# A change to a kernel

A Trainium2 kernel in Tile. Each change is traced through the code before it is run; then its result is given, and at the end why.

## The inputs

From the reference program:

~~~python
D_MODEL = 1024
BATCH = 1
SEQ = 256
DEPTH = 2
A_HEADS = 8
A_HEAD_DIM = 64
IDX_HEADS = 8
IDX_DIM = 64
TOPK_MAX = 256
B_HEADS = 8
Q_RANK = 256
KV_RANK = 128
NOPE_DIM = 64
ROPE_DIM = 32
V_DIM = 64
ROPE_THETA = 10000.0
NUM_BUCKETS = 32
MAX_DISTANCE = 128
D_FF = 2816
CONV_WIDTH = 3
Q_BLOCK = 128
LN_EPS = 1e-5
RMS_EPS = 1e-6
DEEPNORM_ALPHA = (2 * DEPTH) ** 0.25
DEEPNORM_BETA = (8 * DEPTH) ** -0.25
A_WIDTH = A_HEADS * A_HEAD_DIM
B_WIDTH = B_HEADS * V_DIM
SPLIT_SIZES = (A_WIDTH, A_WIDTH, A_WIDTH, IDX_HEADS * IDX_DIM, IDX_DIM, IDX_HEADS,
               Q_RANK, KV_RANK, ROPE_DIM, D_MODEL, D_MODEL)
IN_WIDTH = sum(SPLIT_SIZES)
kernel_name = "hybrid_dsa_mla_convffn_deepnorm"
~~~

The reference program's inputs, by name, type and shape:

~~~text
x: float32 [1, 256, 1024]
c: float32 [1, 1024]
positions: int32 [1, 256]
rel_bias: float32 [32, 8]
w_ada: float32 [2, 1024, 6144]
b_ada: float32 [2, 6144]
w_in: float32 [2, 1024, 4584]
q_norm_g: float32 [2, 256]
w_uq: float32 [2, 256, 768]
kv_norm_g: float32 [2, 128]
w_ukv: float32 [2, 128, 1024]
w_branch_a: float32 [2, 512, 1024]
w_branch_b: float32 [2, 512, 1024]
w_out: float32 [2, 1024, 1024]
ln1_g: float32 [2, 1024]
ln1_b: float32 [2, 1024]
w_up: float32 [2, 1024, 5632]
conv_w: float32 [2, 3, 5632]
conv_b: float32 [2, 5632]
w_down: float32 [2, 2816, 1024]
ln2_g: float32 [2, 1024]
ln2_b: float32 [2, 1024]
~~~

## The kernel

This version passes the check below. Parts that the changes do not touch are left out, as marked.

~~~python
import math
from contextlib import ExitStack, nullcontext
import numpy as np
import concourse.bass as bass
import concourse.tile as tile
from concourse import mybir
F32 = mybir.dt.float32
F32R = mybir.dt.float32r
BF = mybir.dt.bfloat16
I32 = mybir.dt.int32
AF = mybir.ActivationFunctionType
OP = mybir.AluOpType
AX = mybir.AxisListType
P = 128
D = 1024
T = 256
L = 2
KD = D // P
HEADS = 8
FF = 2816
NFF = FF // P
TOPK = T // 4
ALPHA = float((2 * L) ** 0.25)
LN_EPS = 1e-5
RMS_EPS = 1e-6
NEG = -3.0e38
TAKEN = -3.4e38
BIG = 1.0e30
G1 = 12
NATIVE = 3
ADA0 = ((0,), (1,), (2,), (3,), (4,), (5,), (6,), (7,))
SIGNS = 8
AHEAD, RAW, NHI, NLO = 3, 4, 4, 4
WV = (1, 1, 2, 1, 1, 1, 1, 1)
ORD = 0
GATES = (3, 2)
OUTV = (3, 7)
KRT = 1
X0 = 2
LAG0, LAG1, LAG2 = 5, 4, 1
CUTS = {("ada", 0, 8): (1024,), ("g1", 0, 0): (512,)}
G2 = 8
UPAIRS = NFF - G2 // 2
V_BADA, V_QG, V_KVG, V_L1G, V_L1B, V_L2G, V_L2B, V_CW, V_CB = 0, 48, 50, 51, 59, 67, 75, 83, 215
VL = 259
V_R, V_RP = L * VL, L * VL + 8
NVEC = L * VL + 16
C_ID, C_TRI, C_LO, C_FRQ, C_PH, C_SG = 0, 128, 256, 257, 258, 260
NCST = 261
QA, KA, VA, IQ, IK, IW, CQ, CKV, KR, GA, GB = 0, 512, 1024, 1536, 2048, 2112, 2120, 2376, 2504, 2536, 3560
def _units():
    out = []
    def gap(w, which):
        if which in GAPS:
            w.append((("adap",) + GAPS[which], "adap", 2048))
    for l in range(L):
# ... lines 57 to 62 left out
        for i in range(2):
            w.append((("qa", l, i), "w", 2048))
        w.append((("uq", l), "w", 2048))
        w.append((("ukv", l), "w", 1024))
# ... lines 67 to 89 left out
        ada = _ada_after(l)
        for key, kind, width in w:
            out.append((key, kind, width))
            for a in ada.pop(key, ()):
                out.append((("ada",) + a, "ada", 2048))
        assert not ada, ada
    return out
GAPS = {("ln1", 0): (1, 8), ("ln2", 0): (1, 40), ("ln1", 1): (1, 44)}
def _ada_after(l):
    out = {}
    for (layer, n), key in zip(_ada_list(), ADA_AT):
        if key[1] == l:
            out.setdefault(key, []).append((layer, n, n + 1))
    return out
def _ada_list():
    r = [(0, n) for n in range(16, 48, 2)] + [(1, n) for n in range(0, 48, 2)]
    return [x for x in r if x not in GAPS.values()]
ADA_AT = [
    ("va", 0, 1), ("gb", 0, 1), ("gb", 0, 2), ("gb", 0, 2), ("gb", 0, 2), ("gb", 0, 3), ("gb", 0, 3), ("gb", 0, 3),
    ("wb", 0, 0), ("wb", 0, 0), ("wb", 0, 0), ("wb", 0, 0), ("wa", 0, 0), ("wo", 0, 0), ("wo", 0, 3), ("upp", 0, 8),
    ("dn", 0, 0, 2), ("dn", 0, 1, 0), ("dn", 0, 1, 1), ("dn", 0, 1, 1), ("dn", 0, 1, 2), ("dn", 0, 2, 0),
    ("dn", 0, 3, 0), ("g1", 1, 0), ("g1", 1, 3), ("g1", 1, 5), ("g1", 1, 7), ("ga", 1, 2), ("gb", 1, 1), ("gb", 1, 2),
    ("gb", 1, 2), ("wb", 1, 1), ("wa", 1, 0), ("wa", 1, 1), ("wo", 1, 0), ("upp", 1, 15), ("dn", 1, 2, 1),
]
def _build(nc, tc, ctx, stream, xt, cbc, ctr, posl, vecs, cst, outp, dbg=None):
    cp = ctx.enter_context(tc.tile_pool(name="cp", bufs=1))
    wp = ctx.enter_context(tc.tile_pool(name="wp", bufs=1))
    ap_ = ctx.enter_context(tc.tile_pool(name="ap", bufs=1))
    pp = ctx.enter_context(tc.tile_pool(name="pp", bufs=1, space=bass.MemoryType.PSUM))
    V, S, PE = nc.vector, nc.scalar, nc.tensor
    def big(tag, name, dt=F32, shape=(P, 4, T)):
        return ap_.tile(list(shape), dt, name=name, tag=tag)
    def bank(tag, name):
        return pp.tile([P, 512], F32, name=name, tag=tag, bufs={"mm": 3, "at": 4, "st": 1}[tag])
    pos_i = wp.tile([P, 64 + T], I32, name="pos_i", tag="cv", bufs=4)
    vec = cp.tile([P, NVEC], F32, name="vec")
    cs = cp.tile([P, NCST], F32, name="cs")
    cb = cp.tile([P, D], F32, name="cb")
    XA = cp.tile([P, KD, T], F32, name="XA")
    XB = cp.tile([P, KD, T], F32, name="XB")
    crow = XA[0:1, 0:4].rearrange("p a b -> p (a b)")
    onerow = cp.tile([1, P], F32, name="onerow")
    ct = cp.tile([P, KD], F32, name="ct")
    nc.sync.dma_start(crow, cbc)
    V.memset(onerow, 1.0)
    def vcol(l, off, n=1):
        return vec[:, l * VL + off:l * VL + off + n]
    units = _units()
    offs, items, first = [], [], {}
    o = 0
    for u, (key, kind, width) in enumerate(units):
        offs.append(o)
        o += P * width
        first[key] = len(items)
        for c in range(0, width, 1024):
            items.append((u, c, min(1024, width - c)))
    uidx = {u[0]: i for i, u in enumerate(units)}
    hf0 = {}
    raws, split = {}, {}
    state = {"dma": 0, "item": 0, "lo": None}
    mod = [cp.tile([P, 48], F32, name=f"mod{l}") for l in range(L)]
    def after(x):
        return tc.issue_after(x.ins) if x is not None else nullcontext()
    def load(upto):
        while state["dma"] <= min(upto, len(units) - 1):
            u = state["dma"]
            if units[u][0][:2] == ("g1", 0):
                k = units[u][0][2]
                k0, k1 = (0, 1) if k == 0 else (k, k + 2) if k % 2 else (0, 0)
                if k1:
                    k1 = min(k1, KD)
                    nc.sync.dma_start(XB[:, k0:k1], xt[:, k0:k1])
            if units[u][0] == ("qa", 0, 0):
                nc.sync.dma_start(ct, ctr)
                S.activation(ct, ct, AF.Silu)
# ... lines 165 to 170 left out
            t = wp.tile([P, 2048], F32, name=f"raw{u}", tag="raw", bufs=RAW)
            w = units[u][2]
            src = stream[offs[u]:offs[u] + P * w].rearrange("(p w) -> p w", w=w)
            cuts = CUTS.get(units[u][0][:3], ())
            for c, e in zip((0,) + cuts, cuts + (w,)):
                nc.sync.dma_start(t[:, c:e], src[:, c:e])
            if u == 0:
                nc.sync.dma_start(vec[:, :V_QG], vecs[:, :V_QG])
            raws[u] = t
            state["dma"] += 1
    def emit_item(i):
        u, c, n = items[i]
        key, kind, width = units[u]
        load(u)
        raw = raws[u]
        if kind == "adap":
            pass
        elif kind == "ada":
            l, j = key[1], key[2 + c // 1024]
            with after(state["lo"]):
                V.scalar_tensor_tensor(out=raw[:, c:c + D], in0=raw[:, c:c + D], scalar=1.0, in1=cb, op0=OP.mult, op1=OP.mult,
                                       accum_out=mod[l][:, j:j + 1])
            j0 = key[2]
            if key[3] != j0 + 1:
# ... lines 195 to 197 left out
        else:
            hi = wp.tile([P, 1024], F32R, name=f"hi{i}", tag="whi", bufs=NHI)
            lo = wp.tile([P, 1024], F32R, name=f"lo{i}", tag="wlo", bufs=NLO)
            if key[0] == "g1" and key[1] == 0 and c:
                n -= NATIVE * P
            cuts = tuple(x - c for x in CUTS.get(key, ()) if c < x < c + n)
            for a, e in zip((0,) + cuts, cuts + (n,)):
                S.activation(hi[:, a:e], raw[:, c + a:c + e], AF.Copy)
                x = V.tensor_sub(lo[:, a:e], raw[:, c + a:c + e], hi[:, a:e].bitcast(F32))
# ... lines 207 to 210 left out
    def gap_fill(which, after):
# ... lines 212 to 217 left out
        with tc.issue_after(after.ins):
            for k in range(KD):
                PE.matmul(b[:, :T], ct[:, k:k + 1].to_broadcast([P, P]), raw[:, k * T:(k + 1) * T],
                          start=(k == 0), stop=(k == KD - 1))
        sc = wp.tile([P, P], F32, name=f"adapx{l}{j}", tag="mt", bufs=1)
        for n in range(2):
            V.scalar_tensor_tensor(out=sc, in0=b[:, n * P:(n + 1) * P], scalar=1.0, in1=ident, op0=OP.mult, op1=OP.mult,
                                   accum_out=mod[l][:, j + n:j + n + 1])
        V.tensor_add(mod[l][:, j:j + 2], mod[l][:, j:j + 2], vcol(l, V_BADA + j, 2))
    def advance(i):
        while state["item"] <= min(i, len(items) - 1):
            emit_item(state["item"])
            state["item"] += 1
    def ahead(i, n):
        while n > 0 and i + 1 < len(items):
            i += 1
            if units[items[i][0]][1] == "w":
                n -= 1
        return i
    def get(key, part=0):
        i = first[key] + part
        advance(ahead(i, AHEAD))
        return split[i]
    def mm3(out, whl, xhl, wcol, xsl, start, stop, passes=(0, 1, 2)):
        for p in passes:
            PE.matmul(out, whl[p // 2][:, wcol], xhl[p % 2][xsl], start=start and p == 0, stop=stop and p == 2,
                      skip_group_check=True)
    load(0)
    for h in range(2):
        b = bank("at", f"cb{h}")
        PE.matmul(b, onerow, crow[:, h * 512:(h + 1) * 512], start=True, stop=True)
        S.activation(cb[:, h * 512:(h + 1) * 512], b, AF.Silu)
    load(RAW - 1)
    V.tensor_scalar_add(vcol(0, V_BADA + 8, 8), vcol(0, V_BADA + 8, 8), 1.0)
    V.tensor_scalar_add(vcol(0, V_BADA + 32, 8), vcol(0, V_BADA + 32, 8), 1.0)
    ident = cs[:, C_ID:C_ID + P]
    ones1k = cp.tile([P, P], F32, name="ones1k")
    ones256 = cp.tile([P, P], F32, name="ones256")
    identb = cp.tile([P, P], BF, name="identb")
    future = cp.tile([P, 384], F32, name="future")
    trib = cp.tile([P, P], BF, name="trib")
    rope = cp.tile([P, T], F32, name="rope")
    biast = cp.tile([P, HEADS, 384], F32, name="biast")
    def consts():
        for o in (8, 32):
            V.tensor_scalar_add(vcol(1, V_BADA + o, 8), vcol(1, V_BADA + o, 8), 1.0)
        V.memset(ones1k, 1.0 / 1024)
        V.memset(ones256, 1.0 / 256)
        V.tensor_copy(identb, ident)
        tri = cs[:, C_TRI:C_TRI + P]
        V.memset(future[:, P:2 * P], 0.0)
        for c in (0, 2 * P):
            V.tensor_scalar(future[:, c:c + P], tri, -1.0, NEG, OP.add, OP.mult)
        V.tensor_scalar(trib, tri, -1.0, BIG, OP.add, OP.mult)
    posf = wp.tile([P, 64 + T], F32, name="posf", tag="pr", bufs=5)
    def rope_table():
        ang = wp.tile([P, T], F32, name="ang", tag="pr", bufs=5)
        kk = wp.tile([P, T], F32, name="kk", tag="rsA", bufs=1)
        V.tensor_scalar_mul(ang, posf[:, 64:], cs[:, C_FRQ:C_FRQ + 1])
        V.tensor_scalar(kk, ang, 1.0 / (2 * math.pi), cs[:, C_PH + 1:C_PH + 2], OP.mult, OP.add)
        V.tensor_scalar_add(kk, kk, 12582912.0)
        V.tensor_scalar_add(kk, kk, -12582912.0)
        c1 = 6.28125
        c2 = float(np.float32(np.round((2 * math.pi - c1) * 2 ** 20) / 2 ** 20))
        c3 = float(np.float32(2 * math.pi - c1 - c2))
        for c in (c1, c2, c3):
            V.scalar_tensor_tensor(ang, kk, -c, ang, OP.mult, OP.add)
        V.tensor_scalar_add(ang, ang, cs[:, C_PH:C_PH + 1])
        V.tensor_scalar(ang, ang, 3.141592, -3.141592, OP.min, OP.max)
        S.activation(rope, ang, AF.Sin)
    dparts = [cp.tile([P, 32], BF, name=f"dp{j}") for j in range(3)]
    thr = cp.tile([P, 64], F32, name="thr")
    def bias_prep():
        V.tensor_copy(posf, pos_i)
        V.tensor_scalar(thr, posf[:, :64], cs[:, C_LO:C_LO + 1], -1.0, OP.add, OP.mult)
        V.tensor_scalar_add(thr, thr, 0.5)
        rest = cp.tile([P, HEADS], F32, name="drest")
        part = cp.tile([P, HEADS], BF, name="dpart")
        V.tensor_scalar_mul(rest, vec[:, V_R:V_R + 8], 0.5)
        V.scalar_tensor_tensor(rest, vec[:, V_RP:V_RP + 8], cs[:, C_SG:C_SG + 1], rest, OP.mult, OP.add)
        for j in range(3):
            V.memset(dparts[j], 0.0)
# ... lines 300 to 304 left out
    steps = [ap_.tile([P, 8, T], BF, name=f"step{j}", tag=t) for j, t in enumerate(("q0", "q1", "k0", "k1"))]
    steps += [ap_.tile([P, 16, P], BF, name=f"step{j + 4}", tag=t) for j, t in enumerate(("va", "vb"))]
    blocks = [0]
    def bias_rest():
        for g in range(KD * SIGNS, 64):
            bias_signs(g)
            if g % 4 == 3:
                yield
        while blocks[0] < 6:
            bias_block(blocks[0])
            blocks[0] += 1
            yield
    def bias_signs(g):
        st = steps[g // 8][:, g % 8] if g < 32 else steps[4 + (g - 32) // 16][:, g % 16]
        S.activation(st, posf[:, 64 + (0 if g < 32 else P):], AF.Sign, bias=thr[:, g:g + 1])
    def bias_block(n):
        sb, half, q = ((0, 0, 0), (0, 0, 1), (0, 1, 0), (0, 1, 1), (1, 0, 1), (1, 1, 1))[n]
        b = bank("st", f"bb{n}")
        for gl in range(16):
            g = sb * 32 + half * 16 + gl
            st = steps[g // 8][:, g % 8, q * P:(q + 1) * P] if g < 32 else steps[4 + (g - 32) // 16][:, g % 16]
            for j in range(3):
                PE.matmul(b[:, gl * 32:gl * 32 + 32], st, dparts[j], start=(gl == 0 and j == 0), stop=(j == 2),
                          skip_group_check=True)
        o = (0 if q == 0 else P) + sb * P + half * 64
        S.activation(biast[:, :, o:o + 64].rearrange("p h s -> p s h"), b.rearrange("p (s h) -> p s h", h=HEADS), AF.Copy)
    tmp_n = [0]
    def tmp(tag, shape=(P, T), dt=F32, bufs=2):
        tmp_n[0] += 1
        return wp.tile(list(shape), dt, name=f"{tag}_{tmp_n[0]}", tag=tag, bufs=bufs)
    def rsqrt(v, w):
        y = tmp("cv" if w > T else "rsA", (P, w), bufs=4 if w > T else 1)
        a = tmp("cv" if w > T else "sq", (P, w), bufs=4 if w > T else 2)
        S.activation(y, v, AF.Abs_reciprocal_sqrt)
        S.activation(a, y, AF.Square)
        V.scalar_tensor_tensor(v, a, -0.5, v, OP.mult, OP.mult)
        last = V.scalar_tensor_tensor(y, v, 1.5, y, OP.add, OP.mult)
        return y, last
    def weave(main, side, a=1, b=1):
        m = s = True
        while m or s:
            for _ in range(a):
                if m:
                    m = next(main, "end") != "end"
            for _ in range(b):
                if s:
                    s = next(side, "end") != "end"
    def run(gen):
        for _ in gen:
            pass
    hh = [None, None]
    def new_h(name):
        hh[0] = ap_.tile([P, KD, T], F32R, name=f"hh{name}", tag="hh")
        hh[1] = ap_.tile([P, KD, T], F32R, name=f"hl{name}", tag="hl")
    def kinner(key, parts, kper, nt, xhl, evict, tag="mm", name=""):
        banks = [bank(tag, f"{name}b{j}") for j in range(nt // 2)]
        for part in range(parts):
            whl = get(key, part)
            for kk in range(kper):
                k = part * kper + kk
                for n in range(nt):
                    mm3(banks[n // 2][:, (n % 2) * T:(n % 2 + 1) * T], whl, xhl,
                        slice((kk * nt + n) * P, (kk * nt + n + 1) * P), (slice(None), k),
                        start=(k == 0 and n % 2 == 0), stop=(k == parts * kper - 1))
                if kk % 2 == 1 or nt > 2:
                    yield
        for j, b in enumerate(banks):
            evict(j, b)
    def layer(l, hchunk, xres):
        new = lambda s: f"{s}{l}"
# ... lines 375 to 378 left out
        for k in range(KD):
# ... lines 380 to 383 left out
            for n, passes in [(n, (0, 2)) for n in range(G1)] + [(n, (1,)) for n in range(G1)] if k == 0 else \
                    [(n, (0, 1, 2)) for n in range(G1)]:
                whl = whl0 if n < 8 else whl1
                if l == 0 and n >= G1 - NATIVE:
                    if 0 not in passes:
                        continue
                    PE.matmul(banks[n // 2][:, (n % 2) * T:(n % 2 + 1) * T], raws[uidx[("g1", l, k)]][:, n * P:(n + 1) * P],
                              hf0[k], start=(k == 0 and n % 2 == 0), stop=(k == KD - 1), skip_group_check=True)
                    continue
                mm3(banks[n // 2][:, (n % 2) * T:(n % 2 + 1) * T], whl, hx, slice((n % 8) * P, (n % 8 + 1) * P),
                    (slice(None), k), start=(k == 0 and n % 2 == 0), stop=(k == KD - 1), passes=passes)
            if l == 0:
                if k == 0:
                    bias_prep()
                for g in range(k * SIGNS, min(64, (k + 1) * SIGNS)):
                    bias_signs(g)
                if blocks[0] < 6 and (16, 16, 32, 32, 48, 64)[blocks[0]] <= min(64, (k + 1) * SIGNS) - 2:
                    bias_block(blocks[0])
                    blocks[0] += 1
        iq = big("iq", new("iq"))
        misc = big("misc", new("misc"))
        ka = big("ka", new("ka"))
        ik2 = ap_.tile([P, T], F32, name=new("ik2"), tag="ik2")
        for j, (t, o) in enumerate(((iq, 0), (iq, 2), (misc, 0), (misc, 2), (ka, 0), (ka, 2))):
            S.activation(t[:, o:o + 2].rearrange("p a b -> p (a b)"), banks[j], AF.Copy)
        S.activation(ik2[64:128], banks[2][0:64, :T], AF.Copy)
        kx = misc[:, 0]
        qa = big("qa", new("qa"))
        va = ap_.tile([P, 2, 512], F32, name=new("va"), tag="va")
        iw8 = ap_.tile([P, 2, HEADS], F32, name=new("iw8"), tag="iw8")
        scr = ap_.tile([P, 384], F32, name=new("scr"), tag="scr")
        selm = ap_.tile([P, 384], BF, name=new("selm"), tag="selm")
        nhl = (big("g0", new("nh"), F32R), big("g1", new("nl"), F32R))
        rstd = [None]
        def main_qa():
            for i in range(2):
                def ev(j, b, i=i):
                    S.activation(qa[:, 2 * i:2 * i + 2].rearrange("p a b -> p (a b)"), b, AF.Copy, scale=0.125)
                yield from kinner(("qa", l, i), 2, 4, 2, hx, ev, name=new(f"qa{i}"))
        def side_scores():
            sq = big("g2", new("sq"))
            S.activation(sq[:, 0:3], misc[:, 1:4], AF.Square)
            b = bank("st", new("rms"))
            V.tensor_add(sq[:, 1], sq[:, 1], sq[:, 2])
            PE.matmul(b[:, :T], ones256, sq[:, 1], start=True, stop=True, skip_group_check=True)
            PE.matmul(b[:, T:], ones256, sq[:, 0], start=False, stop=True, skip_group_check=True)
            krot = tmp("pr", bufs=5)
            nc.sync.dma_start(krot[96:112], misc[80:96, 0])
            nc.sync.dma_start(krot[112:128], misc[64:80, 0])
            bt = bank("at", new("iwt"))
            for q in range(2):
                PE.transpose(bt[:, q * P:(q + 1) * P], kx[:, q * P:(q + 1) * P], ident)
            for q in range(2):
                V.tensor_scalar_mul(iw8[:, q], bt[:, q * P + 96:q * P + 96 + HEADS], float(IDXS))
            v = tmp("cv", (P, 512), bufs=4)
            V.tensor_scalar(v[:, :T], b[:, :T], 1.0, RMS_EPS, OP.mult, OP.add)
            V.tensor_scalar(v[:, T:], b[:, T:], 2.0, RMS_EPS, OP.mult, OP.add)
            rstd[0], _ = rsqrt(v, 512)
            yield
            nf = big("g3", new("nf"))
            for j in range(3):
                src = misc[:, 2 + j] if j < 2 else misc[:, 1]
                g = vcol(l, V_QG + j)
                V.scalar_tensor_tensor(nf[:, j], src, g, rstd[0][:, 0:T] if j < 2 else rstd[0][:, T:], OP.mult, OP.mult)
            S.activation(nhl[0][:, 0:3], nf[:, 0:3], AF.Copy)
            V.tensor_sub(nhl[1][:, 0:3], nf[:, 0:3], nhl[0][:, 0:3].bitcast(F32))
            t1 = tmp("rl", (P, 384))
            V.tensor_mul(t1[64:96, :T], krot[96:128], rope[96:128])
            krt = tmp("rl", (P, 384))
            V.tensor_mul(krt[64:96, :T], kx[64:96], rope[64:96])
            V.tensor_add(krt[64:96, :T], krt[64:96, :T], t1[64:96, :T])
            for half in range(2):
                for r in (64, 96):
                    src = krt[64:96, :T].unsqueeze(1).to_broadcast([32, 4, T])
                    if KRT:
                        nc.sync.dma_start(kT[half][r:r + 32], src)
                    else:
                        S.activation(kT[half][r:r + 32], src, AF.Copy)
            yield
            for t in range(HEADS // 2):
                bs = [bank("at", new(f"sc{2 * t + e}")) for e in range(2)]
                for c, keys, start in ((slice(0, P), slice(0, P), True), (slice(P, 384), slice(0, T), False)):
                    qs = slice(0, P) if start else slice(P, T)
                    for e in range(2):
                        o = 64 * e
                        PE.matmul(bs[e][:, c], iq[o:o + 64, t, qs], (kx, ik2)[e][o:o + 64, keys], start=start, stop=True,
                                  skip_group_check=True)
                for e in range(2):
                    h = 2 * t + e
                    rl = tmp("rl", (P, 384))
                    S.activation(rl, bs[e][:, :384], AF.Relu, scale=0.125)
                    prev, op = (scr, OP.add) if h else (future, OP.subtract)
                    V.scalar_tensor_tensor(scr[:, 0:P], rl[:, 0:P], iw8[:, 0, h:h + 1], prev[:, 0:P], OP.mult, op)
                    V.scalar_tensor_tensor(scr[:, P:], rl[:, P:], iw8[:, 1, h:h + 1], prev[:, P:], OP.mult, op)
                    if e == 0:
                        yield
                yield
        kT = [ap_.tile([P, 4, T], F32, name=new(f"kT{i}"), tag=f"k{i}") for i in range(2)]
        qT = [ap_.tile([P, 4, T], F32, name=new(f"qT{i}"), tag=f"q{i}") for i in range(2)]
        vb = ap_.tile([P, 2, 512], F32, name=new("vb"), tag="vb")
        def main_low():
            w0 = get(("uq", l), 0)
            w1 = get(("uq", l), 1)
            for j in range(4):
                b = bank("mm", new(f"uq{j}"))
                for hj in range(2):
                    h = 2 * j + hj
                    for k, whl in ((0, w0), (1, w1)):
                        mm3(b[:, hj * T:(hj + 1) * T], whl, nhl, slice(h * P, (h + 1) * P), (slice(None), k),
                            start=(hj == 0 and k == 0), stop=(k == 1))
                q = qT[j // 2][:, (2 * j) % 4:(2 * j) % 4 + 2]
# ... lines 495 to 499 left out
            for j in range(2):
                b = bank("mm", new(f"uk{j}"))
                for n in range(2):
                    mm3(b[:, n * T:(n + 1) * T], wk, nhl, slice((2 * j + n) * P, (2 * j + n + 1) * P), (slice(None), 2),
                        start=(n == 0), stop=True)
                bv = b.rearrange("p (a b) -> p a b", a=2)
                kv = kT[j].rearrange("p (a two) b -> p a two b", two=2)
# ... lines 507 to 509 left out
            for q in range(2):
                b = bank("mm", new(f"uv{q}"))
                sl = slice(q * P, (q + 1) * P)
                for n, (a, c) in enumerate(((0, 0), (0, 1), (1, 0))):
                    PE.matmul(b, nhl[a][:, 2, sl], wk[c][:, 512:1024], start=(n == 0), stop=(n == 2), skip_group_check=True)
                S.activation(vb[:, q], b, AF.Copy)
                yield
        def main_va():
            for i in range(2):
                b = bank("mm", new(f"va{i}"))
                for part in range(2):
                    whl = get(("va", l, i), part)
                    for kk in range(4):
                        k = part * 4 + kk
                        for q in range(2):
                            sl = slice(q * P, (q + 1) * P)
                            for n, (a, c) in enumerate(((0, 0), (0, 1), (1, 0))):
                                PE.matmul(b[:, q * T:(q + 1) * T], hx[a][:, k, sl], whl[c][:, kk * T:(kk + 1) * T],
                                          start=(k == 0 and q == 0 and n == 0), stop=(k == KD - 1 and n == 2),
                                          skip_group_check=True)
                        if kk % 2 == 1:
                            yield
                S.activation(va[:, :, i * T:(i + 1) * T], b.rearrange("p (q c) -> p q c", q=2), AF.Copy)
        gt = [None] * 4
        def main_gate(which, i0, i1):
            for i in range(i0, i1):
                slot = (0 if which == "ga" else 2) + i // 2
                if gt[slot] is None:
                    gt[slot] = big(f"g{slot}", new(f"gate{slot}"))
                def ev(j, b, i=i, slot=slot):
                    o = 2 * (i % 2)
                    S.activation(gt[slot][:, o:o + 2].rearrange("p a b -> p (a b)"), b, AF.Tanh, scale=0.5)
                yield from kinner((which, l, i), 2, 4, 2, hx, ev, name=new(f"{which}{i}"))
        def side_topk():
            for r in range(TOPK // 8):
                for sl in (slice(0, P), slice(P, 384)):
                    m8 = tmp("m8", (P, 8), bufs=4)
                    V.max(out=m8, in_=scr[:, sl])
                    V.match_replace(out=scr[:, sl], in_to_replace=m8, in_values=scr[:, sl], imm_value=TAKEN)
                yield
            V.scalar_tensor_tensor(scr, scr, -3.2e38, future, OP.is_le, OP.is_gt)
            V.tensor_scalar(selm, scr, -1.0, BIG, OP.add, OP.mult)
            yield
        def attention(kind, y):
            prob, pt = {}, {}
            vals = vb if kind == "b" else va
            ssum = tmp("ssum", (P, HEADS, 2), bufs=2)
            rsum = tmp("rsum", (P, HEADS, 2), bufs=2)
            cuts = (slice(0, P), slice(P, 384))
            yb = [None]
            def logits(t):
                bs = [bank("at", new(f"{kind}l{2 * t + e}")) for e in range(2)]
                if kind == "b":
                    for e in range(2):
                        q, k = qT[t // 2][:, (2 * t + e) % 4], kT[t // 2][:, (2 * t + e) % 4]
                        for c in (slice(0, P), slice(2 * P, 3 * P)):
                            PE.matmul(bs[e][:, c], identb, trib, start=(c.start == 0), stop=False, skip_group_check=True)
                        PE.matmul(bs[e][:, 0:P], q[:, 0:P], k[:, 0:P], start=False, stop=True, skip_group_check=True)
                        PE.matmul(bs[e][:, P:384], q[:, P:T], k, start=False, stop=True, skip_group_check=True)
                else:
                    for e in range(2):
                        PE.matmul(bs[e][:, 0:384], identb, selm, start=True, stop=False, skip_group_check=True)
                    for c, qs, keys in ((cuts[0], cuts[0], cuts[0]), (cuts[1], slice(P, T), slice(0, T))):
                        for e in range(2):
                            o = 64 * e
                            PE.matmul(bs[e][:, c], qa[o:o + 64, t, qs], ka[o:o + 64, t, keys], start=False, stop=True,
                                      skip_group_check=True)
                for e in range(2):
                    h, b = 2 * t + e, bs[e]
                    p = tmp("pr", (P, 384), bufs=5)
                    mx = tmp("mx", (P, 2), bufs=4)
                    nm = tmp("nm", (P, 2), bufs=4)
                    if kind == "b":
                        for j, sl in enumerate(cuts):
                            V.tensor_reduce(out=mx[:, j:j + 1], in_=b[:, sl], axis=AX.X, op=OP.max)
                        sc, src = float((64 + 32) ** -0.5), b
                    else:
                        for j, sl in enumerate(cuts):
                            V.tensor_tensor_reduce(out=p[:, sl], in0=b[:, sl], in1=biast[:, h, sl], scale=1.0, scalar=NEG,
                                                   op0=OP.add, op1=OP.max, accum_out=mx[:, j:j + 1])
                        sc, src = 1.0, p
                    V.tensor_scalar_mul(nm, mx, -sc)
                    for j, sl in enumerate(cuts):
                        S.activation(p[:, sl], src[:, sl], AF.Exp, bias=nm[:, j:j + 1], scale=sc,
                                     accum_out=ssum[:, h, j:j + 1])
                    prob[h] = p
            def turn(t):
                for h in (2 * t, 2 * t + 1):
                    b = bank("at", new(f"{kind}t{h}"))
                    p = prob.pop(h)
                    for j in range(3):
                        PE.transpose(b[:, j * P:(j + 1) * P], p[:, j * P:(j + 1) * P], ident)
                    pt[h] = tmp("cv", (P, 384), bufs=4)
                    S.activation(pt[h], b[:, :384], AF.Copy)
            def values(t):
                for h in (2 * t, 2 * t + 1):
                    hc = slice(h * 64, h * 64 + 64)
                    if h % 4 == 0:
                        yb[0] = bank("st", new(f"{kind}y{h}"))
                    p = pt.pop(h)
                    y0 = yb[0][:, (h % 4) * 64:(h % 4) * 64 + 64]
                    y1 = yb[0][:, T + (h % 4) * 64:T + (h % 4) * 64 + 64]
                    PE.matmul(y0, p[:, 0:P], vals[:, 0, hc], start=(h % 4 == 0), stop=True, skip_group_check=True)
                    PE.matmul(y1, p[:, P:2 * P], vals[:, 0, hc], start=False, stop=False, skip_group_check=True)
                    PE.matmul(y1, p[:, 2 * P:3 * P], vals[:, 1, hc], start=False, stop=True, skip_group_check=True)
                    if h % 4 == 3:
                        hs = slice(h - 3, h + 1)
                        V.reciprocal(rsum[:, hs], ssum[:, hs])
                        for q in range(2):
                            V.tensor_mul(
                                y[:, q, (h - 3) * 64:(h + 1) * 64].rearrange("p (a d) -> p a d", a=4),
                                yb[0][:, q * T:(q + 1) * T].rearrange("p (a d) -> p a d", a=4),
                                rsum[:, hs, q].unsqueeze(2).to_broadcast([P, 4, 64]))
            n = HEADS // 2
            for step in range(n + 2):
                if step < n:
# ... lines 626 to 631 left out
                yield
        def to_features(ytok, yhl, kind):
            for j in range(2):
                b = bank("at", new(f"{kind}f{j}"))
                for n in range(2):
                    for q in range(2):
                        f = 2 * j + n
                        PE.transpose(b[:, n * T + q * P:n * T + (q + 1) * P], ytok[:, q, f * P:(f + 1) * P], ident)
                hi = yhl[0][:, 2 * j:2 * j + 2].rearrange("p a b -> p (a b)")
                lo = yhl[1][:, 2 * j:2 * j + 2].rearrange("p a b -> p (a b)")
                S.activation(hi, b, AF.Copy)
                V.tensor_sub(lo, b, hi.bitcast(F32))
                yield
        def chain(*gens):
            for g in gens:
                yield from g
        weave(main_qa(), chain(side_scores(), bias_rest() if l == 0 else iter(())), WV[0], WV[1])
        ytb = ap_.tile([P, 2, 512], F32, name=new("ytb"), tag="iq")
# ... lines 650 to 652 left out
        yta = ap_.tile([P, 2, 512], F32, name=new("yta"), tag="vb")
        weave(main_gate("gb", GATES[1], 4), chain(to_features(ytb, ybhl, "b"), attention("a", yta)), WV[6], WV[7])
        yahl = (big("k0", new("yah"), F32R), big("k1", new("yal"), F32R))
        def ev_b(i):
            def ev(j, b):
                g = gt[2 + i][:, 2 * j:2 * j + 2].rearrange("p a b -> p (a b)")
                V.scalar_tensor_tensor(g, g, 1.0, b, OP.add, OP.mult)
            return ev
        new_h(new("g"))
        mx_ = (hh[0], hh[1])
        def ev_a(i):
            def ev(j, b):
                g = gt[i][:, 2 * j:2 * j + 2].rearrange("p a b -> p (a b)")
                g2 = gt[2 + i][:, 2 * j:2 * j + 2].rearrange("p a b -> p (a b)")
                V.scalar_tensor_tensor(g, g, 1.0, b, OP.add, OP.mult)
                V.tensor_add(g, g, g2)
                n = 4 * i + 2 * j
                hi = mx_[0][:, n:n + 2].rearrange("p a b -> p (a b)")
                lo = mx_[1][:, n:n + 2].rearrange("p a b -> p (a b)")
                S.activation(hi, g, AF.Copy)
                V.tensor_sub(lo, g, hi.bitcast(F32))
            return ev
        def main_branch(which, i, xhl, ev):
            yield from kinner((which, l, i), 2, 2, 4, xhl, ev, tag="at" if i else "mm", name=new(f"{which}{i}"))
# ... lines 677 to 682 left out
        gh = ap_.tile([P, 8], F32, name=new("gh"), tag="gh")
        V.tensor_scalar_mul(gh, mod[l][:, 16:24], 0.5)
        lnst = ln_begin(new("ln1"), gh, 0)
        for i in range(4):
            if i < 3:
                run(kinner(("wo", l, i), 2, 4, 2, mx_, lambda j, b, i=i: lnst["y"](i, b), name=new(f"wo{i}")))
            else:
                w0, w1 = get(("wo", l, i), 0), get(("wo", l, i), 1)
                for j in range(2):
                    b = bank("mm", new(f"wo3{j}"))
                    for k in range(KD):
                        mm3(b[:, :T], (w0, w1)[k // 4], mx_, slice((k % 4 * 2 + j) * P, (k % 4 * 2 + j + 1) * P),
                            (slice(None), k), start=(k == 0), stop=(k == KD - 1))
                    lnst["y"](3, b, (j,), T * j)
            if i < 3:
# ... lines 698 to 703 left out
        def h2t(i):
            c = i // 4
            if c not in h2:
                n = min(4, NFF - 4 * c)
                a, b_ = [("iq", "misc"), ("ka", "qa"), ("va", "vb"), ("q0", "q1"), ("k0", "k1"), ("g0", "g1")][c]
                h2[c] = (big(a, new(f"h2h{c}"), F32R), big(b_, new(f"h2l{c}"), F32R))
            return [t[:, i % 4] for t in h2[c]]
        def ev_up(i, b):
            t = tmp("cv", (P, 512), bufs=4)
            for half in range(2):
                c = i + NFF * half
                S.activation(t[:, half * T:(half + 1) * T], b[:, half * T:(half + 1) * T], AF.Identity,
                             scale=vcol(l, V_CW + 88 + c), bias=vcol(l, V_CB + c))
            for half in range(2):
                c = i + NFF * half
                o = half * T
                V.scalar_tensor_tensor(t[:, o + 1:o + T], b[:, o:o + T - 1], vcol(l, V_CW + 44 + c), t[:, o + 1:o + T], OP.mult, OP.add)
                V.scalar_tensor_tensor(t[:, o + 2:o + T], b[:, o:o + T - 2], vcol(l, V_CW + c), t[:, o + 2:o + T], OP.mult, OP.add)
            S.activation(t[:, :T], t[:, :T], AF.Silu)
            f = tmp("sq", (P, T), bufs=2)
            V.tensor_mul(f, t[:, :T], t[:, T:])
            hi, lo = h2t(i)
# ... lines 726 to 729 left out
        for k in range(KD):
# ... lines 731 to 733 left out
            for n, passes in [(n, (0, 2)) for n in range(G2)] + [(n, (1,)) for n in range(G2)] if k == 0 else \
                    [(n, (0, 1, 2)) for n in range(G2)]:
                mm3(banks[n // 2][:, (n % 2) * T:(n % 2 + 1) * T], whl, hx2, slice(n * P, (n + 1) * P),
                    (slice(None), k), start=(k == 0 and n % 2 == 0), stop=(k == KD - 1), passes=passes)
        queue = list(enumerate(banks))
        for i in range(UPAIRS):
            if i >= X0:
                lnst["x"](i - X0)
            run(kinner(("upp", l, i), 2, 4, 2, hx2, lambda j, b, i=i: queue.append((G2 // 2 + i, b)),
                       tag="at" if i % 7 < 3 or i % 7 == 6 else "mm", name=new(f"upp{i}")))
            while len(queue) > max(LAG0 - i // LAG1, LAG2):
                ev_up(*queue.pop(0))
        for q in queue:
            ev_up(*q)
        lnst = ln_begin(new("ln2"), mod[l][:, 40:48], 1)
        for n in range(3):
            b = bank("mm", new(f"dn{n}"))
            for c in range(3):
                for part in range(2):
                    whl = get(("dn", l, n, c), part)
                    for kk in range(4 if (c < 2 or part == 0) else 2):
                        k = c * 8 + part * 4 + kk
                        xh = h2[k // 4]
                        for j in range(2):
                            mm3(b[:, j * T:(j + 1) * T], whl, xh, slice((kk * 2 + j) * P, (kk * 2 + j + 1) * P),
                                (slice(None), k % 4), start=(k == 0 and j == 0), stop=(k == NFF - 1))
            lnst["y"](n, b)
            lnst["after"](n)
        for j in range(2):
            b = bank("mm", new(f"dn3{j}"))
            for k in range(NFF):
                whl = get(("dn", l, 3, 2 * j + k // 16), k % 16 // 8)
                mm3(b[:, :T], whl, h2[k // 4], slice(k % 8 * P, (k % 8 + 1) * P), (slice(None), k % 4),
                    start=(k == 0), stop=(k == NFF - 1))
            lnst["y"](3, b, (j,), T * j)
# ... lines 769 to 775 left out
    def ln_begin(name, gcol, which):
# ... lines 777 to 780 left out
        def bc(t, n):
            return t.unsqueeze(1).to_broadcast([P, n, T])
        def y(i, b, js=(0, 1), o=0):
            for j in js:
                n = 2 * i + j
                V.scalar_tensor_tensor(XB[:, n], b[:, j * T - o:(j + 1) * T - o], gcol[:, n:n + 1], XA[:, n], OP.mult, OP.add)
                if n == KD - 2:
                    S.activation(sqs[:, 2], XB[:, n], AF.Square)
# ... lines 789 to 791 left out
                if n == KD - 1:
# ... lines 793 to 795 left out
                    parts = [(acc[:, 0], acc[:, 2])] + ([] if which else [(XB[:, n - 1], sqs[:, 2])]) + [(XB[:, n], sqs[:, 3])]
                    for m, pair in enumerate(parts):
                        for bank_, src in zip(sums[1:], pair):
                            st["pe"] = PE.matmul(bank_[:, :T], ones1k, src, start=(m == 0), stop=(m == len(parts) - 1),
                                                 skip_group_check=True)
        def after(i):
            if i == 0:
                sums[0] = bank("at", f"{name}m")
                PE.matmul(sums[0][:, :T], ones1k, XB[:, 0], start=True, stop=True, skip_group_check=True)
                mt = tmp("mt", bufs=1)
                S.activation(mt, sums[0][:, :T], AF.Copy, scale=float(KD))
                V.tensor_sub(XA[:, 4:8], XA[:, 4:8], bc(mt, 4))
                st["mt"] = mt
# ... lines 809 to 813 left out
            if i == 2:
                S.activation(sqs[:, 0:2], XB[:, 4:6], AF.Square)
                V.tensor_add(acc[:, 0:2], acc[:, 0:2], XB[:, 4:6])
                V.tensor_add(acc[:, 2:4], acc[:, 2:4], sqs[:, 0:2])
                warm = tmp("warm", (P, 1), bufs=1)
                S.activation(warm, XB[:, 4, 0:1], AF.Abs_reciprocal_sqrt)
                f = acc.rearrange("p (a two) b -> p a two b", two=2)
# ... lines 821 to 823 left out
    def ln_end(st, l, go, bo, sc, sh):
# ... lines 825 to 827 left out
        A = B = None
        if sc is not None:
            A = ap_.tile([P, 8], F32, name=f"{name}A", tag="lnA")
            B = ap_.tile([P, 8], F32, name=f"{name}B", tag="lnB")
# ... lines 832 to 834 left out
        ag = ap_.tile([P, 8], F32, name=f"{name}ag", tag="lnag")
        ab = ap_.tile([P, 8], F32, name=f"{name}ab", tag="lnab")
# ... lines 837 to 852 left out
        def norm(k):
            if k:
                with tc.issue_after(last.ins):
                    V.tensor_sub(XB[:, k], XB[:, k], b[:, :T])
                    V.tensor_mul(XB[:, k], XB[:, k], y)
        def hchunk(k):
            norm(k)
            hf = tmp("rl", bufs=2)
            for dst in (hh[0][:, k], hf):
                if (dst is hf and k == 1) or (dst is not hf and k == 0):
                    V.tensor_scalar(dst, XB[:, k], A[:, k:k + 1], B[:, k:k + 1], OP.mult, OP.add)
                else:
                    st["hh"] = S.activation(dst, XB[:, k], AF.Identity, scale=A[:, k:k + 1], bias=B[:, k:k + 1])
            V.tensor_sub(hh[1][:, k], hf, hh[0][:, k].bitcast(F32))
        def xnew(k):
            if k < KD:
                with tc.issue_after(st["hh"].ins):
                    S.activation(XA[:, k], XB[:, k], AF.Identity, scale=ag[:, k:k + 1], bias=ab[:, k:k + 1])
# ... lines 871 to 900 left out
    def h0(k):
        hf = hf0[k] = tmp("rl", bufs=2)
        sc, sh = mod[0][:, 8 + k:9 + k], mod[0][:, k:k + 1]
        advance(first[("ada", 0, 8 + k, k)] + 1)
        V.tensor_scalar(hf, XB[:, k], sc, sh, OP.mult, OP.add)
        S.activation(hh[0][:, k], XB[:, k], AF.Identity, scale=sc, bias=sh)
        V.tensor_sub(hh[1][:, k], hf, hh[0][:, k].bitcast(F32))
        if k == KD - 1:
            consts()
            rope_table()
    def xa0(k):
        S.activation(XA[:, k], XB[:, k], AF.Copy, scale=ALPHA)
# ... lines 913 to 916 left out
IDXS = HEADS ** -0.5
def _pack(w, k0, k1, cols):
    sub = w[k0 * P:k1 * P].reshape(k1 - k0, P, -1)[:, :, cols]
    return np.ascontiguousarray(sub.transpose(1, 0, 2)).reshape(P, -1)
# ... lines 921 to 930 left out
    for key, kind, width in _units():
# ... lines 932 to 967 left out
def _host_vecs(i):
    col = lambda v: v.reshape(-1, P).T
    out = []
    for l in range(L):
        out += [col(i["b_ada"][l]), col(i["q_norm_g"][l]), col(i["kv_norm_g"][l]), col(i["ln1_g"][l]), col(i["ln1_b"][l]),
                col(i["ln2_g"][l]), col(i["ln2_b"][l])] + [col(i["conv_w"][l][j]) for j in range(3)] + [col(i["conv_b"][l])]
    rb = i["rel_bias"]
    out += [np.tile(rb, (4, 1)), np.tile(np.roll(rb, 1, axis=0), (4, 1))]
    return np.ascontiguousarray(np.concatenate(out, axis=1))
def _host_consts():
# ... lines 978 to 982 left out
    c[:, C_LO] = np.tile(np.array(lo, np.float32), 4)
# ... lines 984 to 992 left out
def _arrays(inputs):
    i = {k: np.asarray(v) for k, v in inputs.items()}
    pos = i["positions"][0]
    posl = np.concatenate([np.repeat(pos.reshape(64, 4).T, 32, axis=0), np.tile(pos, (P, 1))], axis=1)
# ... lines 997 to 1005 left out
def kernel(**inputs):
    import concourse.bacc as bacc
    from concourse.bass_utils import run_bass_kernel_spmd
    nc = bacc.Bacc("TRN2", target_bir_lowering=False, num_devices=1)
    arrays = _arrays(inputs)
    args = [nc.dram_tensor(n, a.shape, mybir.dt.from_np(a.dtype), kind="ExternalInput").ap() for n, a in arrays.items()]
    out = nc.dram_tensor("out", (P, KD, T), F32, kind="ExternalOutput").ap()
    with tile.TileContext(nc) as tc, ExitStack() as ctx:
        _build(nc, tc, ctx, *args, out)
    r = run_bass_kernel_spmd(nc, [arrays], core_ids=[0])
    o = r.results[0]["out"]
    return np.ascontiguousarray(o.transpose(2, 1, 0).reshape(1, T, D))
~~~

## The check

Each version is built for the chip and then run in the instruction-level simulator with its race detector on. The run must end, and the outputs must be finite and agree with the reference within bounds. A version can fail by a data race, a semaphore race, a deadlock, NaN or inf, wrong values, a read of memory that it has not written, or a refusal by the build. The simulator fills memory that was never written with NaN and refuses most reads of bytes that still belong to an earlier tile. Tile gives a tile its slot at its first write; tiles of one tag take their slots in the order in which the code first writes them, while other ready work may be reordered; a deadlock over slots is found when the kernel is built.

## Change 1, to the kernel above

~~~diff
--- before.py
+++ after.py
@@ -128,7 +128,7 @@
     XA = cp.tile([P, KD, T], F32, name="XA")
     XB = cp.tile([P, KD, T], F32, name="XB")
     crow = XA[0:1, 0:4].rearrange("p a b -> p (a b)")
-    onerow = cp.tile([1, P], F32, name="onerow")
+    onerow = wp.tile([1, P], F32, name="onerow", tag="cv", bufs=4)
     ct = cp.tile([P, KD], F32, name="ct")
     nc.sync.dma_start(crow, cbc)
     V.memset(onerow, 1.0)
@@ -253,9 +253,7 @@
     ident = cs[:, C_ID:C_ID + P]
     ones1k = cp.tile([P, P], F32, name="ones1k")
     ones256 = cp.tile([P, P], F32, name="ones256")
-    identb = cp.tile([P, P], BF, name="identb")
     future = cp.tile([P, 384], F32, name="future")
-    trib = cp.tile([P, P], BF, name="trib")
     rope = cp.tile([P, T], F32, name="rope")
     biast = cp.tile([P, HEADS, 384], F32, name="biast")
     def consts():
@@ -263,12 +261,10 @@
             V.tensor_scalar_add(vcol(1, V_BADA + o, 8), vcol(1, V_BADA + o, 8), 1.0)
         V.memset(ones1k, 1.0 / 1024)
         V.memset(ones256, 1.0 / 256)
-        V.tensor_copy(identb, ident)
         tri = cs[:, C_TRI:C_TRI + P]
         V.memset(future[:, P:2 * P], 0.0)
         for c in (0, 2 * P):
             V.tensor_scalar(future[:, c:c + P], tri, -1.0, NEG, OP.add, OP.mult)
-        V.tensor_scalar(trib, tri, -1.0, BIG, OP.add, OP.mult)
     posf = wp.tile([P, 64 + T], F32, name="posf", tag="pr", bufs=5)
     def rope_table():
         ang = wp.tile([P, T], F32, name="ang", tag="pr", bufs=5)
@@ -412,7 +408,6 @@
         va = ap_.tile([P, 2, 512], F32, name=new("va"), tag="va")
         iw8 = ap_.tile([P, 2, HEADS], F32, name=new("iw8"), tag="iw8")
         scr = ap_.tile([P, 384], F32, name=new("scr"), tag="scr")
-        selm = ap_.tile([P, 384], BF, name=new("selm"), tag="selm")
         nhl = (big("g0", new("nh"), F32R), big("g1", new("nl"), F32R))
         rstd = [None]
         def main_qa():
@@ -548,7 +543,7 @@
                     V.match_replace(out=scr[:, sl], in_to_replace=m8, in_values=scr[:, sl], imm_value=TAKEN)
                 yield
             V.scalar_tensor_tensor(scr, scr, -3.2e38, future, OP.is_le, OP.is_gt)
-            V.tensor_scalar(selm, scr, -1.0, BIG, OP.add, OP.mult)
+            V.tensor_scalar(scr, scr, -1.0, BIG, OP.add, OP.mult)
             yield
         def attention(kind, y):
             prob, pt = {}, {}
@@ -557,40 +552,41 @@
             rsum = tmp("rsum", (P, HEADS, 2), bufs=2)
             cuts = (slice(0, P), slice(P, 384))
             yb = [None]
+            bm = {}
+            def masked_bias(t):
+                for h in (2 * t, 2 * t + 1):
+                    bm[h] = tmp("bm", (P, 384), bufs=4)
+                    nc.gpsimd.tensor_add(bm[h], biast[:, h], scr)
             def logits(t):
                 bs = [bank("at", new(f"{kind}l{2 * t + e}")) for e in range(2)]
                 if kind == "b":
                     for e in range(2):
                         q, k = qT[t // 2][:, (2 * t + e) % 4], kT[t // 2][:, (2 * t + e) % 4]
-                        for c in (slice(0, P), slice(2 * P, 3 * P)):
-                            PE.matmul(bs[e][:, c], identb, trib, start=(c.start == 0), stop=False, skip_group_check=True)
-                        PE.matmul(bs[e][:, 0:P], q[:, 0:P], k[:, 0:P], start=False, stop=True, skip_group_check=True)
+                        PE.matmul(bs[e][:, 0:P], q[:, 0:P], k[:, 0:P], start=True, stop=True, skip_group_check=True)
                         PE.matmul(bs[e][:, P:384], q[:, P:T], k, start=False, stop=True, skip_group_check=True)
                 else:
-                    for e in range(2):
-                        PE.matmul(bs[e][:, 0:384], identb, selm, start=True, stop=False, skip_group_check=True)
+                    if t == 0:
+                        masked_bias(0)
+                    if t + 1 < HEADS // 2:
+                        masked_bias(t + 1)
                     for c, qs, keys in ((cuts[0], cuts[0], cuts[0]), (cuts[1], slice(P, T), slice(0, T))):
                         for e in range(2):
                             o = 64 * e
-                            PE.matmul(bs[e][:, c], qa[o:o + 64, t, qs], ka[o:o + 64, t, keys], start=False, stop=True,
-                                      skip_group_check=True)
+                            PE.matmul(bs[e][:, c], qa[o:o + 64, t, qs], ka[o:o + 64, t, keys], start=(c.start == 0),
+                                      stop=True, skip_group_check=True)
                 for e in range(2):
                     h, b = 2 * t + e, bs[e]
                     p = tmp("pr", (P, 384), bufs=5)
                     mx = tmp("mx", (P, 2), bufs=4)
                     nm = tmp("nm", (P, 2), bufs=4)
-                    if kind == "b":
-                        for j, sl in enumerate(cuts):
-                            V.tensor_reduce(out=mx[:, j:j + 1], in_=b[:, sl], axis=AX.X, op=OP.max)
-                        sc, src = float((64 + 32) ** -0.5), b
-                    else:
-                        for j, sl in enumerate(cuts):
-                            V.tensor_tensor_reduce(out=p[:, sl], in0=b[:, sl], in1=biast[:, h, sl], scale=1.0, scalar=NEG,
-                                                   op0=OP.add, op1=OP.max, accum_out=mx[:, j:j + 1])
-                        sc, src = 1.0, p
+                    add = future if kind == "b" else bm.pop(h)
+                    sc = float((64 + 32) ** -0.5) if kind == "b" else 1.0
+                    for j, sl in enumerate(cuts):
+                        V.tensor_tensor_reduce(out=p[:, sl], in0=b[:, sl], in1=add[:, sl], scale=1.0, scalar=NEG,
+                                               op0=OP.add, op1=OP.max, accum_out=mx[:, j:j + 1])
                     V.tensor_scalar_mul(nm, mx, -sc)
                     for j, sl in enumerate(cuts):
-                        S.activation(p[:, sl], src[:, sl], AF.Exp, bias=nm[:, j:j + 1], scale=sc,
+                        S.activation(p[:, sl], p[:, sl], AF.Exp, bias=nm[:, j:j + 1], scale=sc,
                                      accum_out=ssum[:, h, j:j + 1])
                     prob[h] = p
             def turn(t):
~~~

### Trace

1. The hunks, in order.
   - `onerow` moves from pool `cp` to pool `wp`, tag `cv`, 4 slots, shape [1,128] F32.
   - `identb` and `trib` (bf16, [P,128]) lose their tiles and their writes in `consts`.
   - `selm` (bf16, [P,384]) is removed, and `side_topk` now writes the mask into `scr` in place.
   - `attention` gains `bm` and `masked_bias`, a GpSimd add into tag `bm`, 4 slots of 1536 bytes.
   - `logits` loses the identity matmuls, so the `start` flags move in the `at` banks.
   - The row maximum of both kinds now comes from `tensor_tensor_reduce` into `p`, and the Exp reads and writes `p`.

2. `onerow` in tag `cv`. Its first write is `V.memset(onerow, 1.0)`, before `load(0)`. `pos_i` shares the tag, and its write is in left-out lines. Its readers are the two matmuls `PE.matmul(b, onerow, crow[...])`. Can four slots run out here? With `onerow` and `pos_i` there are at most two holders before the first `tmp("cv", ...)`. The two matmuls wait only on the memset, the `crow` DMA and `at` banks, so the slot comes free. The slot is already at least 2048 bytes because of the (P, 512) tiles. Both operands start at partition 0 with K=1. This is sound.

3. Removed names. Printed uses of `identb`, `trib` and `selm` were only in `consts`, `side_topk` and `logits`, and all are gone. Lines 626 to 631 in `attention` are left out; nothing is assumed about them. `ident` still serves the transposes.

4. Space. Removed bytes per partition: 256 + 256 for the bf16 tiles, 768 for `selm`, 512 for `onerow`, in all 1792. Added: 4 × 1536 = 6144. Growth is 4352 bytes. Many tiles lie in left-out lines, so the total cannot be formed and no refusal can be derived.

5. The in-place mask of the top-k. After the `is_le`/`is_gt` line, `scr` is 1 for a selected key and 0 otherwise. The new line gives (1-1)·1e30 = 0 and (0-1)·1e30 = -1e30. Input and output are the same elements of an F32 tile, so there is no shifted overlap for a two-port mode to spoil. Values match those of `selm`.

6. `nc.gpsimd.tensor_add(bm[h], biast[:, h], scr)`. All three operands are SBUF F32 of [P,384], which GpSimd may access. `biast` is written by the `bias_block` copies on ScalarE and `scr` by the top-k on VectorE, and Tile tracks both. Slots: at t=0 heads 0, 1, 2, 3 take the four. At t=1 heads 4 and 5 need the slots of heads 0 and 1, whose last readers are the reduces already written at t=0. At t=2 heads 6 and 7 take those of heads 2 and 3. At t=3 nothing is added, and heads 6 and 7 are popped. Neither reduce depends on a later `bm`, so no cycle arises. Sum for an unselected key: bias - 1e30, which is finite.

7. PSUM flags, kind "a". For each of the two banks the first matmul is `c = cuts[0]` with `start=True`, columns 0 to 127. The second is columns 128 to 383 with `start=False`. The Trainium skill's page on PSUM says that the first clears the bits of the whole bank over the quadrants written, and a later matmul overwrites where the bit is clear. Columns 128 to 383 are therefore overwritten with the new product. The two row halves (o=0 and o=64) write separate banks, so two row tiles never share one. Kind "b" has the same form: 0 to 127 starts, 128 to 383 follows. Every column read, 0 to 383, is written.

8. The new reduce for its operands. `in0=b` is in PSUM and `in1=add` in SBUF, so only one tensor input is from PSUM. `p` is fully written through both cuts before the Exp reads it, and the in-place Exp covers the same slice. Tile orders VectorE before ScalarE.

9. The value of `add`, kind "a", is right by steps 5 and 6: logit + bias + (0 or -1e30).

10. The value of `add`, kind "b": `add = future`, combined by `op0=OP.add`. What sign does `future` have at a forbidden key? The removed line `V.tensor_scalar(trib, tri, -1.0, BIG, OP.add, OP.mult)` gave 0 where tri=1 and -1e30 where tri=0, so tri=0 means forbidden. The table in `consts` is `V.tensor_scalar(future[:, c:c + P], tri, -1.0, NEG, OP.add, OP.mult)`. With NEG = -3e38 and tri=0 this is (-1)·(-3e38) = +3e38. With tri=1 it is 0.

11. Do the other uses agree? The score path takes `prev, op = (future, OP.subtract)`, so forbidden keys get -3e38 there. The top-k uses `OP.is_gt` against `future`: 1 > 0 keeps a legal key and 1 > 3e38 drops a forbidden one. Both need the positive sign. The new line adds it where a subtraction would be needed.

12. By hand for kind "b", head 0. Row 0 of the first query block: key 0 keeps its logit, and keys 1 to 127 become logit + 3e38 = 3e38 (still below the fp32 maximum). `mx` = 3e38. sc is 96^-0.5, about 0.102, so `nm` is about -3.06e37. The legal key gives exp(-3e37) = 0. Row 64: keys 65 to 127 take all the weight. Row 127: no forbidden key, correct. In the second cut, columns 128 to 255 are the zero part of `future` and 256 to 383 carry the mask, so rows 0 to 126 fail again. This holds for all eight heads and both layers.

13. Is the result finite? For forbidden keys the argument is 3e38·sc + nm. If the product is rounded to fp32 before the add, it cancels exactly to 0, each weight is 1, `ssum` is the number of forbidden keys, and the output is a finite average of the values of future keys. The skill's ScalarE page says that silicon applies scale and bias as one fused multiply-add with one rounding. Then a residue up to about 1e30 would remain, giving inf, or zero sums followed by NaN. Which of the two the simulator computes is not shown. The printed code settles only that the weights are wrong.

14. Weighing. Slots, accumulation flags, operand legality and the in-place writes close. The reversed causal mask of the "b" attention is certain on every schedule, in 254 of 256 query rows. Forecast: wrong values, with NaN or inf as the second possibility through the residue of step 13, and a space refusal as an uncounted remainder.

Verdict before the run: it gives wrong values (chance of passing: 3 in 100).

### Result

The version produced NaN or inf.

~~~text
NonfiniteError: dt.float32@pr_41_1685_set:[[384, 128], [1, 128]]_acted has 8128 nonfinite elements, 49.609375%
~~~

## Trying a fix

Steps 10 to 13 found it: `future` is +3e38 at forbidden keys. The 8128 nonfinite elements are 127·128/2, the forbidden triangle of a [128,128] cut, 49.609375% of 16384. They fit step 13's positive residue overflowing Exp. Kind "b" must subtract `future`; its other readers need that sign.

~~~diff
--- before.py
+++ after.py
@@ -580,9 +580,9 @@
                     mx = tmp("mx", (P, 2), bufs=4)
                     nm = tmp("nm", (P, 2), bufs=4)
-                    add = future if kind == "b" else bm.pop(h)
+                    add, op = (future, OP.subtract) if kind == "b" else (bm.pop(h), OP.add)
                     sc = float((64 + 32) ** -0.5) if kind == "b" else 1.0
                     for j, sl in enumerate(cuts):
                         V.tensor_tensor_reduce(out=p[:, sl], in0=b[:, sl], in1=add[:, sl], scale=1.0, scalar=NEG,
-                                               op0=OP.add, op1=OP.max, accum_out=mx[:, j:j + 1])
+                                               op0=op, op1=OP.max, accum_out=mx[:, j:j + 1])
                     V.tensor_scalar_mul(nm, mx, -sc)
                     for j, sl in enumerate(cuts):
~~~

Forbidden keys become logit - 3e38, which is finite. Every row has a legal key, so its maximum is an ordinary logit and Exp gives 0 at forbidden keys. The score path already uses `OP.subtract` as first operand minus `future`. Tiles, slots and flags stay as they were, and the build went through with them. The remaining risk is a different operand order in `tensor_tensor_reduce`, or a fault in the later "a" attention with its GpSimd adds. Chance of passing: 90 in 100.

The patched version passed the check.

The pass confirms that the reversed sign was the whole failure, and no other fault showed behind it in the simulator; the patched version was not run on a chip. The patch cures the fault and keeps every part of the change, the GpSimd adds and the dropped identity matmuls included. It adds no order and gives up nothing. No other printed reader of `future` needs mending.

## Why change 1 failed

The deciding rule is the sign of `future` in the code: a table that is positive at forbidden keys must be subtracted from the logits. Before the change kind "b" never read it; its mask came from `trib`, which is negative there and was added through the identity matmul. A chip would be harmed too: forbidden keys own the maximum whatever the rounding. That the simulator kept an unrounded product's residue is inferred from the count.

The trace in hindsight. Steps 10 to 12 reached the fault and their arithmetic holds, including 254 of 256 rows. Step 13 works out both roundings rightly and leaves the choice between them open. The miss is in step 14 and the verdict, which chose wrong values and put NaN or inf second.

Step 13 had already cited the ScalarE page's single-rounding multiply-add. Under that rule only a residue of exactly zero keeps the output finite. A positive one gives inf at once, and a negative one gives zero sums and then NaN through `V.reciprocal(rsum[:, hs], ssum[:, hs])`. `nm` is a product already rounded to fp32 with sc = 96^-0.5, which is not a power of two, so a nonzero residue was the likely case.

The finite average needed a product rounded apart from the add, against the rule that step 13 had cited. Weighing the two on that basis favoured NaN or inf. The closings of steps 2 to 9 agree with the patched version, which keeps those lines and passed.

To carry over. When an additive mask replaces another, check its sign at a forbidden entry against the operator. If a huge positive value reaches `Exp` with a rounded `-scale * max` bias, work out the fused multiply-add's residue before forecasting finite values.
